# A change to a kernel

A Trainium2 kernel in raw Bass. Each change is traced through the code before it is run; then its result is given, and at the end why.

## The inputs

From the reference program:

~~~python
D_MODEL = 1024
BATCH = 1
SEQ = 256
DEPTH = 2
HEAD_DIM = 64
MLA_HEADS = 6
MLA_NOPE = 64
MLA_ROPE = 32
MLA_V = 64
MLA_QK = MLA_NOPE + MLA_ROPE
Q_LORA = 256
KV_LORA = 128
SWA_HEADS = 6
SWA_KV_HEADS = 2
SWA_GROUP = SWA_HEADS // SWA_KV_HEADS
WINDOW = 128
SB_HEADS = 4
BLOCK = 128
NUM_BUCKETS = 32
MAX_DISTANCE = 128
D_FF = 2816
ROPE_THETA = 10000.0
EPS = 1e-6
MLA_WIDTH = MLA_HEADS * MLA_V
SWA_WIDTH = SWA_HEADS * HEAD_DIM
SB_WIDTH = SB_HEADS * HEAD_DIM
D_MIX = MLA_WIDTH + SWA_WIDTH + SB_WIDTH
IN_SIZES = (Q_LORA, KV_LORA, MLA_ROPE,
            SWA_HEADS * HEAD_DIM, SWA_KV_HEADS * HEAD_DIM, SWA_KV_HEADS * HEAD_DIM,
            3 * SB_HEADS * HEAD_DIM)
D_IN = Q_LORA + KV_LORA + MLA_ROPE + (SWA_HEADS + 2 * SWA_KV_HEADS) * HEAD_DIM + 3 * SB_HEADS * HEAD_DIM
RET_HEADS = D_MODEL // 128
RET_QK_DIM = 64
RET_V_DIM = 128
RET_QK = RET_HEADS * RET_QK_DIM
RET_V = RET_HEADS * RET_V_DIM
CHUNK = 128
ROPE_BASE = 10000.0
POOL_WINDOWS = (2, 4, 8, 16)
def setup_inputs(seed=0):
    out = dict(first_inputs(seed))
    for name, value in second_inputs(seed + 1).items():
        if name != "x":
            out[name + "_2"] = value
    return out
def setup_inputs(seed=0):
    import zlib
    import numpy as np
    out = dict(_drawn_inputs(seed))
    spreads = {}
    factors = {'q_a_norm': 4.73,
     'mla_q_norm': 5.117,
     'mla_k_norm': 5.285,
     'swa_q_norm': 4.613,
     'swa_k_norm': 5.065,
     'sinks': 8.0,
     'b_ada_2': 4.198,
     'norm1_2': 8.0,
     'pool_scale_2': 3.045,
     'norm2_2': 7.736,
     'final_norm_2': 2.843}
    for name, (base, spread) in spreads.items():
        noise = np.random.default_rng([zlib.crc32(name.encode()), seed]).standard_normal(out[name].shape)
        drawn = base * np.exp(spread * noise) if base else spread * noise
        out[name] = __import__('jax').numpy.asarray(drawn.astype(out[name].dtype))
    for name, factor in factors.items():
        out[name] = (out[name] * factor).astype(out[name].dtype)
    return out
~~~

## The kernel

This version passes the check below. Parts that the changes do not touch are left out, as marked.

~~~python
from contextlib import ExitStack
import math
import numpy as np
import concourse.bass as bass
from concourse import mybir
F32 = mybir.dt.float32
F32R = mybir.dt.float32r
I32 = mybir.dt.int32
BF16 = mybir.dt.bfloat16
ALU = mybir.AluOpType
ACT = mybir.ActivationFunctionType
AX = mybir.AxisListType.X
P = 128
SEQ = 256
NT = SEQ // P
D = 1024
KD = D // P
# ... lines 18 to 37 left out
RH, RQK, RV = 8, 64, 128
POOLW = (2, 4, 8, 16)
D_IN2 = 2 * RH * RQK + 2 * RH * RV + 512 + 2 * D
SLOT = 1024
RING = 6
# ... lines 43 to 80 left out
C2_DECAY, C2_POOL = 0, RH * 256
C2_END = C2_POOL + 4 * 384
A_T = 0
A_S = 3072
# ... lines 85 to 106 left out
def constants():
# ... lines 108 to 126 left out
    ang = (np.arange(SEQ, dtype=np.float32)[:, None] * f[None, :]).astype(np.float64).reshape(NT, P, half)
# ... lines 128 to 130 left out
    q = np.arange(SEQ)[None, :]
    for h in range(RH):
        g = np.log1p(-(2.0 ** (-5.0 - h)))
        d = q - row
        c2[:, C2_DECAY + 256 * h:C2_DECAY + 256 * (h + 1)] = np.where(d >= 0, np.exp(g * np.maximum(d, 0)), 0.0) * RQK ** -0.5
    for n, w in enumerate(POOLW):
        t = np.arange(SEQ)
        m = ((t[:, None] <= t[None, :]) & (t[None, :] - t[:, None] < w)) / np.minimum(t + 1.0, w)[None, :] - np.eye(SEQ)
# ... lines 139 to 148 left out
TRB = (6, 7, 4, 5)
TRX_FFN = (6, 7, 0, 1)
TRX_MID = (6, 7, 4, 5)
# ... lines 152 to 156 left out
TRB_MERGED = (4, 6, 5, 7)
QK_BANKS = (4, 5, 2, 3, 4, 5)
STICK_BANKS = (0, 1)
VALUE_BANKS = (6, 7)
OUT_ROWS = (0, 1, 2, 6, 7, 3, 4, 5)
OUT_GROUPS = (((0, 1), 4), ((2, 6), 5), ((7,), 4), ((3, 4), 5), ((5,), 6))
# ... lines 163 to 169 stand in the diff
        eng.wait_ge(sem, value)
def build(nc, A, out):
    with ExitStack() as ctx:
# ... lines 173 to 175 left out
        def S(name):
            if name not in sems:
                sems[name] = ctx.enter_context(nc.semaphore(name))
            return sems[name]
        raw = sb("weights_raw", [P, RING, SLOT])
        whi = sb("weights_hi", [P, RING, SLOT], F32R)
        wlo = sb("weights_lo", [P, RING, SLOT], F32R)
        hhi = sb("hT_hi", [P, KD, SEQ], F32R)
        hlo = sb("hT_lo", [P, KD, SEQ], F32R)
        ahi = sb("actT_hi", [P, 2, 2, SEQ], F32R)
        alo = sb("actT_lo", [P, 2, 2, SEQ], F32R)
# ... lines 187 to 204 left out
        kvhi = sb("latent_kv_hi", [P, 1, SEQ], F32R)
        kvlo = sb("latent_kv_lo", [P, 1, SEQ], F32R)
# ... lines 207 to 213 left out
        bank = [ctx.enter_context(nc.psum_tensor(f"bank{i}", [P, 512], F32)) for i in range(8)]
# ... lines 215 to 232 left out
        pos_q = ar(A_BIAS + 2, SEQ).bitcast(I32)
# ... lines 234 to 236 left out
        posf_i, posf_q = ar(A_BIAS + 352, 2), ar(A_BIAS + 354, SEQ)
# ... lines 238 to 247 left out
        mlaT = ar(A_T, 12 * SEQ).rearrange("p (h n) -> p h n", h=12)
        pairT = ar(A_T2, 9 * SEQ).rearrange("p (h n) -> p h n", h=9)
# ... lines 250 to 255 left out
        sc_t = ar(A_S, 768).rearrange("p (r n) -> p r n", r=2)
        pt_t = ar(A_S + 768, 768).rearrange("p (r n) -> p r n", r=2)
        qk2 = ar(A_QK2, 2048).rearrange("p (t n) -> p t n", t=NT)
        v2 = ar(A_V2, 2048).rearrange("p (t n) -> p t n", t=NT)
# ... lines 260 to 265 stand in the diff
            return w[:, (n + g) % RING, 256:768]
        n = RING
        phases = []
# ... lines 269 to 296 left out
        def x_group(g, i):
            t, c0, w = X_GROUPS[g]
            return hf[:, i % 2, 0:P * w].rearrange("p (k n) -> p k n", k=w), (slice(c0, c0 + w), slice(P * t, P * (t + 1)))
# ... lines 300 to 302 left out
        def parts_at(tiles, c, w):
            return tiles[c // 2][:, c % 2:c % 2 + w, :].rearrange("p k n -> p (k n)")
        def hT_tiles(tile, dst0):
            return [tile[:, dst0 + c:dst0 + c + 2, :] for c in range(0, KD - dst0, 2)]
        def latent(c):
            src = bank[c // 2][:, 256 * (c % 2):256 * (c % 2 + 1)]
# ... lines 309 to 334 left out
        def _(sp):
# ... lines 336 to 339 left out
            def gu_strip(n0, w, col):
                for h in range(2):
                    n = n0 + 2 * h
                    slot = n % RING
                    sp.wait_ge(S("lo_done"), n - RING + 2)
                    for half in range(2):
                        src = w.rearrange("(k p) (s n) -> p k s n", p=P, s=2)[:, 4 * h:4 * h + 4, half, col:col + 256]
                        dst = raw[:, slot:slot + 2, :].rearrange("p u (k s n) -> p (u k) s n", k=2, s=2)[:, :, half, :]
                        sp.dma_start(dst, src).then_inc(S(f"w_loaded{slot // 2}"), 16)
            def rows_pair(n, w, k0):
                slot = n % RING
                sp.wait_ge(S("lo_done"), n - RING + 2)
                for u in range(2):
                    src = w[k0 + u * P:k0 + (u + 1) * P, :]
                    sp.dma_start(raw[:, slot + u, :], src).then_inc(S(f"w_loaded{slot // 2}"), 16)
            def strip_pairs(n0, w, k_chunks, col, width):
                wv = w.rearrange("(k p) n -> p k n", p=P)
                for u in range(k_chunks // 2):
                    nn = n0 + u
                    if u % 2 == 0:
                        sp.wait_ge(S("lo_done"), nn - RING + 2)
                    dst = raw[:, nn % RING, 0:2 * width].rearrange("p (k n) -> p k n", k=2)
                    sp.dma_start(dst, wv[:, 2 * u:2 * u + 2, col:col + width]).then_inc(S(f"w_loaded{nn % RING // 2}"), 16)
            for kind, n0, a in phases:
# ... lines 364 to 375 left out
                elif kind == "mid1":
                    l = a["l"]
                    strip_pairs(n0, A["w_in"][l], KD, 0, 512)
                    if l > 0:
# ... lines 380 to 382 left out
                        for dst, src in ((gq96[:, 0, :], "mla_q_norm"), (gq96[:, 1, :], "mla_k_norm"),
                                         (gw64[:, 0, :], "swa_q_norm"), (gw64[:, 1, :], "swa_k_norm"), (sink[:, :], "sinks")):
                            sp.dma_start(dst, A[src][l].partition_broadcast(P)).then_inc(S("gains_loaded"), 16)
                    strip_pairs(n0 + 4, A["w_in"][l], KD, 512, 512)
                    nn = n0 + 8
                    sp.wait_ge(S("lo_done"), nn - RING + 2)
# ... lines 389 to 393 left out
                    sp.wait_ge(S("lo_done"), nn - RING + 2)
# ... lines 395 to 399 left out
                    for k in range(0, KD, 2):
                        nn = n0 + 20 + k
                        slot = nn % RING
                        sp.wait_ge(S("lo_done"), nn - RING + 2)
# ... lines 404 to 406 left out
                else:
# ... lines 408 to 410 left out
                    for k in range(0, KD, 2):
                        if k == 4:
                            nn = n0 + 48
                            sp.wait_ge(S("lo_done"), nn - RING + 2)
# ... lines 415 to 523 left out
        def _(act):
# ... lines 525 to 529 left out
            def hi(slot, width, loaded, free):
                act.wait_ge(S(f"w_loaded{slot // 2}"), loaded)
                act.wait_ge(S("mm_done"), free)
                nc.scalar.activation(whi[:, slot, 0:width], raw[:, slot, 0:width], ACT.Copy).then_inc(S("hi_done"), 1)
# ... lines 534 to 566 left out
            def x_hi(g):
                src, at = x_group(g, tr[0])
                x_is_scaled(act, o_n[0], g)
                nc.scalar.activation(hhi[:, at[0], at[1]], src, ACT.Copy).then_inc(S("hhi_done"), 1)
# ... lines 571 to 599 left out
            def split_groups(chunks, scale=None, products=None, banks=TRB, tiles=None):
                for c in range(0, chunks, 2):
                    if products is None:
                        turned[0] += 1
                        act.wait_ge(S("tr_ready"), turned[0])
                    else:
                        act.wait_ge(S("mm_done"), products + c // 2)
                    w = min(2, chunks - c)
                    to, src = parts_at(tiles or hT_tiles(hhi, 0), c, w), bank[banks[c // 2]][:, 0:SEQ * w]
                    if scale is None:
                        ins = nc.scalar.activation(to, src, ACT.Copy)
                    else:
                        for k in range(w):
                            part = slice(SEQ * k, SEQ * (k + 1))
                            ins = nc.scalar.activation(to[:, part], src[:, part], ACT.Copy, scale=scale[:, c + k:c + k + 1])
                    ins.then_inc(S("hhi_done"), 1)
                    tr[0] += 1
# ... lines 617 to 631 left out
            def first_phase(a):
# ... lines 633 to 650 left out
                for dst, src in ((gq96[:, 0, :], "mla_q_norm"), (gq96[:, 1, :], "mla_k_norm"),
                                 (gw64[:, 0, :], "swa_q_norm"), (gw64[:, 1, :], "swa_k_norm"), (sink[:, :], "sinks")):
                    act.dma_start(dst, A[src][0].partition_broadcast(P)).then_inc(S("gains_loaded"), 16)
            norm_stage(1, None)
            for kind, n0, a in phases:
# ... lines 656 to 660 left out
                if kind == "ffn":
                    f = ffn_n[0]
                    ffn_n[0] += 1
                    def silu(j, end):
                        act.wait_ge(S("mm_done"), end)
# ... lines 666 to 668 left out
                    def act_hi(j, used):
                        act.wait_ge(S("actT_ready"), STRIPS * f + j + 1)
                        act.wait_ge(S("mm_done"), used)
# ... lines 672 to 695 left out
                elif kind == "mid1":
# ... lines 697 to 699 left out
                    def take(c0, c1, b, end):
                        act.wait_ge(S("mm_done"), end)
# ... lines 702 to 717 left out
                    for c in range(3):
                        act.wait_ge(S("latT_ready"), 2 * m + 1 + c // 2)
                        src, to, _ = latent(c)
# ... lines 721 to 728 left out
                    act.wait_ge(S("mm_done"), n0 + 10)
# ... lines 730 to 738 left out
                    act.wait_ge(S("mm_done"), n0 + 12)
# ... lines 740 to 768 left out
                    def qk_copy(g):
                        act.wait_ge(S("qkT_ready"), 6 * m + g + 1)
                        to, src = qk_turned(g)
                        scale = stat[0:MQK, S_GC + l:S_GC + l + 1] if g < 3 else 1.0
                        nc.scalar.activation(to, src, ACT.Copy, scale=scale).then_inc(S("qkT_copied_act"), 1)
# ... lines 774 to 809 left out
                    def out_hi(g):
                        act.wait_ge(S("outT_ready"), 5 * m + g + 1)
                        for i in range(len(OUT_GROUPS[g][0])):
                            c, src = out_part(g, i)
# ... lines 814 to 837 left out
                else:
# ... lines 839 to 841 left out
                    def strip(s):
                        act.wait_ge(S("mm_done"), n0 + 4 * s + 4)
                        b = bank[STRIP_BANKS[s]]
                        if s in (4, 5):
                            for t in range(NT):
                                ins = nc.scalar.activation(ret[:, t, 512 * (s - 4):512 * (s - 3)], bank[STRIP_BANKS[s] + t][:, :], ACT.Silu)
                            ins.then_inc(S("strip2_copied0"), 1)
                        elif s >= 7:
                            if s == 7:
                                act.wait_ge(S("ret_pv"), RH * (m + 1))
                            for t in range(NT):
                                ins = nc.scalar.activation(gates[:, t, 512 * (s - 7):512 * (s - 6)], bank[STRIP_BANKS[s] + t][:, :], ACT.Sigmoid)
                            ins.then_inc(S("strip2_copied0"), 1)
                        else:
                            dst = {0: qk2[:, 0, 0:512], 1: qk2[:, 0, 512:1024], 2: v2[:, 0, 0:512], 3: v2[:, 0, 512:1024], 6: p2[:, 0, :]}[s]
                            nc.scalar.activation(dst, b[:, :], ACT.Copy).then_inc(S("strip2_copied0"), 1)
# ... lines 858 to 860 left out
                    if m == 0:
                        act.dma_start(con2, A["con2"]).then_inc(S("const2_loaded"), 16)
                    for s in range(8):
                        if s >= 1:
                            split_strip(s)
                            strip(s - 1)
                        if s == 1:
                            gate_rows(1.0)
                        if s == 4:
                            for g in (1, 3):
                                act.wait_ge(S("qkT2_ready"), 4 * m + g + 1)
                                nc.scalar.activation(qkT2[:, 2 * g:2 * g + 2, :].rearrange("p h n -> p (h n)"), bank[6 + g % 2][:, :], ACT.Copy)\
# ... lines 873 to 875 left out
                    act.wait_ge(S("ret_pv"), RH * (m + 1))
# ... lines 877 to 880 left out
                    ins.then_inc(S("sqr_ready"), 1)
                    rms_sqrt("ret_ms", stat[:, 8:24])
                    for u in range(34, 36):
# ... lines 884 to 892 stand in the diff
                            .then_inc(S("phi_done"), 1)
                    hi_static(n0 + 48, 256)
                    hi_static(n0 + 49, 256)
                    for u in range(50, 54):
                        hi_static(n0 + u, SLOT)
                    split_groups(4, vec[:, V_PS + 4 * l:V_PS + 4 * l + 4], products=n0 + 49)
                    for u in range(54, 62):
                        hi_static(n0 + u, SLOT)
                    split_groups(KD, banks=TRB_MERGED)
                    for u in range(4, 8):
                        hi_static(n0 + 58 + u, SLOT)
                    prefetch(n0 + UNITS_MID2)
            norm_stage(o_n[0] + 1, None)
        @block.vector
        def _(dve):
# ... lines 908 to 913 left out
            def lo(slot, width, ready):
                dve.wait_ge(S("hi_done"), ready)
                V.tensor_tensor(wlo[:, slot, 0:width], raw[:, slot, 0:width], whi[:, slot, 0:width].bitcast(F32),
                                ALU.subtract).then_inc(S("lo_done"), 1)
            def lo_static(n, width):
                lo(n % RING, width, n + 1)
            V.memset(stat[:, 84:88], 0.0).then_inc(S("lo_done"), RING)
            V.memset(stat[:, 88:92], 0.0).then_inc(S("mm_done"), RING)
# ... lines 922 to 937 left out
            def mod_store(chunk):
                dve.wait_ge(S("mod_summed"), chunk + 1)
                at = slice(8 * chunk, 8 * (chunk + 1))
# ... lines 941 to 964 left out
            def rope(tiles, cos, sin, heads, half, sem):
# ... lines 966 to 1003 left out
            def x_low(g):
                src, at = x_group(g, tr[0] + g)
                x_is_scaled(dve, scales[0], g)
                dve.wait_ge(S("hhi_done"), tr[0] + g + 1)
                V.tensor_tensor(hlo[:, at[0], at[1]], src, hhi[:, at[0], at[1]].bitcast(F32), ALU.subtract).then_inc(S("hlo_done"), 1)
# ... lines 1009 to 1011 left out
            def split_groups(chunks, scale=None, by_pe=True, banks=TRB, tiles=(None, None)):
                for c in range(0, chunks, 2):
                    w = min(2, chunks - c)
                    hi, to = (parts_at(tiles[i] or hT_tiles((hhi, hlo)[i], 0), c, w) for i in range(2))
                    src = bank[banks[c // 2]][:, 0:SEQ * w]
                    dve.wait_ge(S("hhi_done"), tr[0] + 1)
                    if scale is None:
                        ins = V.tensor_tensor(to, src, hi.bitcast(F32), ALU.subtract)
                    else:
                        for k in range(w):
                            part = slice(SEQ * k, SEQ * (k + 1))
                            ins = V.scalar_tensor_tensor(to[:, part], src[:, part], scale[:, c + k:c + k + 1], hi[:, part].bitcast(F32), ALU.mult, ALU.subtract)
                    ins.then_inc(S("hlo_done"), 1)
                    tr[0] += 1
                    turned[0] += by_pe
            def x_gated(k, end, t, h):
                if t == 1 and h == 1:
                    dve.wait_ge(S("mm_done"), end)
# ... lines 1030 to 1037 left out
            def boundary(k, end, after, ready):
                if after is not None:
# ... lines 1040 to 1042 left out
                    banks = TRX_FFN if after[0] == "ffn" else TRX_MID
# ... lines 1044 to 1103 left out
            for kind, n0, a in phases:
# ... lines 1105 to 1123 left out
                if kind == "ffn":
# ... lines 1125 to 1133 left out
                    def act_lo(j):
                        dve.wait_ge(S("ahi_done"), STRIPS * f + j + 1)
                        V.tensor_tensor(alo[:, j % 2].rearrange("p k n -> p (k n)"), bank[ATB][:, :],
                                        ahi[:, j % 2].rearrange("p k n -> p (k n)").bitcast(F32), ALU.subtract).then_inc(S("alo_done"), 1)
# ... lines 1138 to 1157 left out
                elif kind == "mid1":
# ... lines 1159 to 1161 left out
                    def take(c0, c1, b, end):
                        dve.wait_ge(S("mm_done"), end)
# ... lines 1164 to 1192 left out
                    for c in range(3):
                        dve.wait_ge(S("lat_hi"), 2 * m + 1 + c // 2)
                        src, hi, to = latent(c)
# ... lines 1196 to 1201 left out
                    dve.wait_ge(S("mm_done"), n0 + 10)
# ... lines 1203 to 1206 left out
                    dve.wait_ge(S("mm_done"), n0 + 12)
# ... lines 1208 to 1254 left out
                    def qk_copy(g):
                        dve.wait_ge(S("qkT_ready"), 6 * m + g + 1)
                        to, src = qk_turned(g)
# ... lines 1258 to 1341 left out
                    def out_lo(g):
                        dve.wait_ge(S("out_hi"), 5 * m + g + 1)
                        for i in range(len(OUT_GROUPS[g][0])):
                            c, src = out_part(g, i)
                            ins = V.scalar_tensor_tensor(hlo[:, c, :], src, vec[:, V_ON + 8 * l + c:V_ON + 8 * l + c + 1],
                                                         hhi[:, c, :].bitcast(F32), ALU.mult, ALU.subtract)
# ... lines 1348 to 1371 left out
                else:
# ... lines 1373 to 1375 left out
                    def split_strip(s):
                        for u in range(4):
                            lo_static(n0 + 4 * s + u, SLOT)
                    def strip(s):
                        if s in (0, 1, 2, 3, 6):
# ... lines 1381 to 1389 stand in the diff
                            dve.wait_ge(S("strip2_copied1"), 5 * m + 2)
                            rp = [qk2[:, t, :].rearrange("p (h n) -> p h n", n=RQK) for t in range(NT)]
                            cs = [con[:, C_ROPE2 + 32 * t:C_ROPE2 + 32 * (t + 1)] for t in range(NT)]
                            sn = [con[:, C_ROPE2 + 64 + 32 * t:C_ROPE2 + 64 + 32 * (t + 1)] for t in range(NT)]
                            rope(rp, cs, sn, 16, 32, "rope2_done")
                        if s == 4:
                            for g in (0, 2):
# ... lines 1397 to 1412 stand in the diff
                    dve.wait_ge(S("sqr_ready"), m + 1)
                    rr = stat[:, 8:24].rearrange("p (t h) -> p t h", t=NT)
                    then(V.tensor_reduce(rr, sqr.rearrange("p t (h n) -> p t h n", n=RV), AX, ALU.add))
                    V.tensor_scalar(stat[:, 8:24], stat[:, 8:24], 1.0 / RV, EPS, ALU.mult, ALU.add).then_inc(S("ret_ms"), 1)
                    for t in range(NT):
                        for hh in range(2):
                            c = slice(512 * hh, 512 * (hh + 1))
                            ins = V.tensor_tensor(ret[:, t, c], ret[:, t, c], bank[2 * t + hh][:, :], ALU.mult)
                    ins.then_inc(S("ret_taken"), 1)
                    rooted("ret_ms", stat[:, 8:24])
                    for u in range(34, 36):
                        lo_static(n0 + u, SLOT)
                    dve.wait_ge(S("ret_taken"), m + 1)
                    rv = ret.rearrange("p t (h n) -> p t h n", n=RV)
                    for t in range(NT):
# ... lines 1428 to 1435 stand in the diff
                                        pool_parts(whi, n0 + 48, g).bitcast(F32), ALU.subtract)\
                            .then_inc(S("plo_done"), 1)
                    lo_static(n0 + 48, 256)
                    lo_static(n0 + 49, 256)
# ... lines 1440 to 1446 stand in the diff
                    for t in range(NT):
                        for h in range(2):
# ... lines 1449 to 1455 stand in the diff
                        if h == 0:
                            dve.wait_ge(S("pool_half"), m + 1)
                        else:
                            dve.wait_ge(S("mm_done"), n0 + 58)
                        c, cp = slice(512 * h, 512 * (h + 1)), slice(1024 + 512 * h, 1024 + 512 * (h + 1))
                        for t in range(NT):
# ... lines 1462 to 1468 stand in the diff
            dve.wait_ge(S("final_gain"), 16)
            for t in range(NT):
# ... lines 1471 to 1477 left out
        def _(pe):
            T = nc.tensor
            def products(o, c, t, wh, wl, start, stop, hi_=hhi, lo_=hlo):
                sh, sl = hi_[:, c, P * t:P * (t + 1)], lo_[:, c, P * t:P * (t + 1)]
                T.matmul(o, sh, wh, start=start, stop=False)
                T.matmul(o, sh, wl, start=False, stop=False)
                return T.matmul(o, sl, wh, start=False, stop=stop)
            def strip_unit(slot, ready, u, last, banks, width, hi_=hhi, lo_=hlo):
                pe.wait_ge(S("lo_done"), ready)
                for k in range(2):
                    wh = whi[:, slot, k * width:(k + 1) * width]
                    wl = wlo[:, slot, k * width:(k + 1) * width]
                    for t in range(NT):
                        ins = products(bank[banks[t]][:, 0:width], 2 * u + k, t, wh, wl, u == 0 and k == 0, last and k == 1, hi_, lo_)
                ins.then_inc(S("mm_done"), 1)
# ... lines 1493 to 1495 left out
            def rows_unit(slot, ready, c, first, last, hi_, lo_, first_bank=0):
                pe.wait_ge(S("lo_done"), ready)
                for t in range(NT):
                    for h in range(2):
                        wh = whi[:, slot, 512 * h:512 * (h + 1)]
                        wl = wlo[:, slot, 512 * h:512 * (h + 1)]
                        ins = products(bank[first_bank + 2 * t + h][:, :], c, t, wh, wl, first, last, hi_, lo_)
                ins.then_inc(S("mm_done"), 1)
            def last_rows(n, c, hi_, lo_):
                for t in range(NT):
                    for h in range(2):
                        for u in range(2):
                            if t == 0 and h == 0:
                                pe.wait_ge(S("lo_done"), n + u + 1)
                            wh = whi[:, (n + u) % RING, 512 * h:512 * (h + 1)]
                            wl = wlo[:, (n + u) % RING, 512 * h:512 * (h + 1)]
                            ins = products(bank[2 * t + h][:, :], c + u, t, wh, wl, False, u == 1, hi_, lo_)
                        if t == 0 or h == 0:
                            ins.then_inc(S("acc_done"), 1)
                ins.then_inc(S("mm_done"), 2)
            def mod_sum(chunk):
# ... lines 1517 to 1524 left out
                for j, (col, src) in enumerate(terms):
                    parts = src.rearrange("p (k r j) -> p r k j", r=4, j=32)
# ... lines 1527 to 1537 left out
            def bias_pass(q):
                pe.wait_ge(S("reached"), q + 1)
                need(pe, S("bias_taken"), q)
                for k in range(16):
                    for g in range(4):
                        r = slice(NBUCKET * g, NBUCKET * (g + 1))
                        ins = T.matmul(bank[4 + g][:, 3 * WH * k:3 * WH * (k + 1)], reached[q % 2][r, k, :], bparts[r].rearrange("p q h -> p (q h)"),
# ... lines 1545 to 1552 stand in the diff
                        for t in range(NT):
                            ins = T.transpose(bank[banks[c // 2]][:, 256 * (k - c) + P * t:256 * (k - c) + P * (t + 1)],
                                              src[:, t, P * k:P * (k + 1)], ident)
                    ins.then_inc(S("tr_ready"), 1)
                    tr[0] += 1
            def hT_ready(c):
                pe.wait_ge(S("hlo_done"), tr[0] - KD // 2 + c // 2 + 1)
# ... lines 1560 to 1564 left out
            def x_turn(t, banks):
                for h in range(2):
# ... lines 1567 to 1570 left out
                    for i in range(4):
                        k = 4 * h + i
                        ins = T.transpose(bank[banks[2 * t + h]][:, P * i:P * (i + 1)], xn[:, t, P * k:P * (k + 1)], ident)
                    ins.then_inc(S("tr_ready"), 1)
            def first_strip(n, banks, trx):
                for t in range(NT):
                    for u in range(4):
                        if t == 0:
                            if u == 3 and trx:
                                x_turn(1, trx)
                            pe.wait_ge(S("lo_done"), n + u + 1)
                        pe.wait_ge(S("hlo_done"), tr[0] + X_GROUP_OF[t][u] + 1)
                        for k in range(2):
                            wh = whi[:, (n + u) % RING, 512 * k:512 * (k + 1)]
                            wl = wlo[:, (n + u) % RING, 512 * k:512 * (k + 1)]
                            ins = products(bank[banks[t]][:, :], 2 * u + k, t, wh, wl, u == 0 and k == 0, u == 3 and k == 1)
                        if t == 1:
                            ins.then_inc(S("mm_done"), 1)
                tr[0] += len(X_GROUPS)
            for kind, n0, a in phases:
# ... lines 1591 to 1648 left out
                elif kind == "mid1":
# ... lines 1650 to 1677 left out
                    for u in range(2):
                        n = n0 + 10 + u
                        pe.wait_ge(S("lo_done"), n + 1)
                        for t in range(NT):
                            ins = products(bank[4 + 2 * u + t][:, 0:384], 0, t, whi[:, n % RING, 0:384], wlo[:, n % RING, 0:384], True, True, kvhi, kvlo)
                        ins.then_inc(S("mm_done"), 1)
# ... lines 1684 to 1691 left out
                    def head(h):
# ... lines 1693 to 1695 left out
                        r0 = 64 * (w % 2)
# ... lines 1697 to 1701 left out
                    for u in range(4):
                        n = n0 + 12 + u
                        strip_unit(n % RING, n + 1, u, u == 3, (2, 3), W_WIN)
                        if u == 1:
# ... lines 1706 to 1708 left out
                            for h in range(SH):
                                q, k, _ = head(12 + h)
                                T.matmul(bank[4 + h][:, 0:SEQ], k[:, 0:P], q, start=True, stop=True)
                                T.matmul(bank[4 + h][:, SEQ:384], k[:, P:SEQ], q[:, P:SEQ], start=True, stop=True).then_inc(S("sb_scores"), 1)
                    def qk_turn(g):
                        if g == 4:
                            pe.wait_ge(S("qkT_copied_dve"), 3 * m + 1)
                        if g == 5:
                            pe.wait_ge(S("qkT_copied_act"), 3 * m + 1)
                        for k in range(2):
                            for t in range(NT):
                                ins = T.transpose(bank[QK_BANKS[g]][0:MQK, 256 * k + P * t:256 * k + P * (t + 1)], qk1[:, t, 2 * g + k, :], ident)
                        ins.then_inc(S("qkT_ready"), 1)
# ... lines 1722 to 1748 left out
                    def pv(h, probs, sem):
# ... lines 1750 to 1754 left out
                        T.matmul(bank[b + 1][:, c], probs[:, 2 * P:3 * P], v[1], start=False, stop=True).then_inc(S(sem), 1)
# ... lines 1756 to 1771 left out
                    def out_half(u, h, first):
                        n = n0 + 20 + u
                        pe.wait_ge(S("lo_done"), n + 1)
                        for t in range(NT):
                            wh = whi[:, n % RING, 512 * h:512 * (h + 1)]
                            wl = wlo[:, n % RING, 512 * h:512 * (h + 1)]
                            ins = products(bank[2 * t + h][:, :], OUT_ROWS[u], t, wh, wl, first, False)
                        if h == 1:
                            ins.then_inc(S("mm_done"), 1)
                    pe.wait_ge(S("qkT_copied_dve"), 3 * (m + 1))
                    pe.wait_ge(S("qkT_copied_act"), 3 * (m + 1))
                    for i in range(13):
                        if i < 12:
# ... lines 1785 to 1794 left out
                            T.matmul(bank[i % 2][:, P:384], q[:, P:SEQ], k, start=True, stop=True).then_inc(S("scores_ready"), 1)
# ... lines 1796 to 1808 left out
                        if i >= 1:
# ... lines 1810 to 1813 left out
                            for j in range(3):
                                ins = T.transpose(bank[2 + h % 2][:, P * j:P * (j + 1)], sc_t[:, h % 2, P * j:P * (j + 1)], ident)
# ... lines 1816 to 1835 left out
                    rows_unit(n % RING, n + 1, OUT_ROWS[2], False, False, hhi, hlo)
# ... lines 1837 to 1840 left out
                    for u in range(3, 6):
                        n = n0 + 20 + u
                        pe.wait_ge(S("out_lo"), 5 * m + (2, 3, 4)[u - 3])
                        rows_unit(n % RING, n + 1, OUT_ROWS[u], False, False, hhi, hlo)
                    pe.wait_ge(S("out_lo"), 5 * m + 5)
                    last_rows(n0 + 26, OUT_ROWS[6], hhi, hlo)
                else:
                    m = mid2_n[0]
                    mid2_n[0] += 1
                    by_dve = [0, 1, 2, 3, 6]
                    def copied(s):
# ... lines 1852 to 1863 stand in the diff
                    for s in range(1, 4):
# ... lines 1865 to 1871 stand in the diff
                            for t in range(NT):
# ... lines 1873 to 1905 stand in the diff
                        b, c0 = bank[6 + g // 2], 256 * (g % 2)
                        w = con2[:, C2_POOL + 384 * g:C2_POOL + 384 * (g + 1)]
                        s0, s1 = (p2[:, t, P * g:P * (g + 1)] for t in range(NT))
# ... lines 1909 to 1911 left out
                        if g % 2:
                            ins.then_inc(S("pool_ready"), 1)
                    copied(10)
# ... lines 1915 to 1921 stand in the diff
                        n = n0 + 48 + u
                        pe.wait_ge(S("lo_done"), n + 1)
                        for k in range(2):
                            o = bank[TRB[u]][:, 256 * k:256 * (k + 1)]
                            wh, wl = (w[:, n % RING, P * k:P * (k + 1)] for w in (whi, wlo))
                            p_hi, p_lo = (pool_parts(w, n0 + 48, u)[:, 256 * k:256 * (k + 1)] for w in (whi, wlo))
                            T.matmul(o, wh, p_hi, start=True, stop=False)
                            T.matmul(o, wh, p_lo, start=False, stop=False)
                            ins = T.matmul(o, wl, p_hi, start=False, stop=True)
                        ins.then_inc(S("mm_done"), 1)
# ... lines 1932 to 1951 stand in the diff
                            for i in range(4):
                                k, t = 2 * g + i // 2, i % 2
# ... lines 1954 to 1961 stand in the diff
                            merged(1)
                        pe.wait_ge(S("hlo_done"), split + u // 2)
                        rows_unit(n % RING, n + 1, u, u == 0, False, hhi, hlo)
                    pe.wait_ge(S("hlo_done"), split + 3)
                    last_rows(n0 + 64, 6, hhi, hlo)
INPUTS = ["x", "c", "positions", "rel_bias", "norm_g", "w_mod", "b_mod", "w_ffn1_gu", "w_ffn1_down", "w_in", "q_a_norm",
          "kv_a_norm", "w_uq", "w_ukv", "mla_q_norm", "mla_k_norm", "swa_q_norm", "swa_k_norm", "sinks", "out_norm",
          "w_out", "w_ffn2_gu", "w_ffn2_down", "c_2", "w_ada_2", "b_ada_2", "norm1_2", "w_in_2", "w_ret_o_2",
          "w_pool_grp_2", "pool_scale_2", "w_pool_o_2", "w_out_2", "norm2_2", "w_ffn_in_2", "w_ffn_out_2", "final_norm_2"]
# ... lines 1971 to 1996 left out
def kernel(**inputs):
# ... lines 1998 to 2001 left out
    con, con2 = constants()
# ... lines 2003 to 2005 left out
    for name, a in list(laid.items()) + [("con", con), ("con2", con2)]:
# ... lines 2007 to 2013 left out
~~~

## The check

Each version is built for the chip and then run in the instruction-level simulator with its race detector on. The run must end, and the outputs must be finite and agree with the reference within bounds. A version can fail by a data race, a semaphore race, a deadlock, NaN or inf, wrong values, a read of memory that it has not written, or a refusal by the build. The simulator fills memory that was never written with NaN and refuses most reads of bytes that still belong to an earlier tile.

## Change 1, to the kernel above

~~~diff
--- before.py
+++ after.py
@@ -163,7 +163,9 @@
 V_GQ, V_GK = 366, 368
 S_MIX, S_NSQ, S_GC = 60, 66, 82
 S_WROOT, S_WTMP, S_MROOT, S_MTMP = 96, 112, 128, 132
-STRIP_BANKS = [2 * (s % 3) for s in range(7)] + [4, 6, 0, 2]
+STRIP_BANKS = [0, 2, 4, 0, 2, 0, 4, 4, 6, 0, 2]
+STRIP_AFTER = {3: 0, 4: 1, 5: 3, 6: 2, 7: 6}
+SCORE_BANKS = (6, 7, 6, 7, 4, 5, 6, 7)
 PREFETCH = 4
 def need(eng, sem, value):
     if not isinstance(value, int) or value > 0:
@@ -260,6 +262,7 @@
         gates = ar(A_QK2, 4096).rearrange("p (t n) -> p t n", t=NT)
         ret = ar(A_RET, 2048).rearrange("p (t n) -> p t n", t=NT)
         p2 = ar(A_P2, 1024).rearrange("p (t n) -> p t n", t=NT)
+        aT = [w[:, :, :, :].rearrange("p a b n -> p (a b) n") for w in (ahi, alo)]
         qkT2 = ar(A_T, 2048).rearrange("p (h n) -> p h n", h=8)
         con2 = ar(A_C2, C2_END)
         def pool_parts(w, n, g):
@@ -884,9 +887,11 @@
                         hi_static(n0 + u, SLOT)
                     for s in range(9, 12):
                         strip(s - 2)
+                        if s == 11:
+                            split_groups(4, tiles=[ahi[:, 0], ahi[:, 1]])
                         split_strip(s)
                     strip(10)
-                    split_groups(KD)
+                    split_groups(4, banks=TRB[2:4], tiles=hT_tiles(hhi, 4))
                     for g in range(2):
                         act.wait_ge(S("pool_ready"), 2 * m + g + 1)
                         nc.scalar.activation(pool_parts(whi, n0 + 48, g), bank[6 + g][:, :], ACT.Copy)\
@@ -1381,9 +1386,23 @@
                             dve.wait_ge(S("mm_done"), n0 + 4 * s + 4)
                             dst = {0: qk2[:, 1, 0:512], 1: qk2[:, 1, 512:1024], 2: v2[:, 1, 0:512], 3: v2[:, 1, 512:1024], 6: p2[:, 1, :]}[s]
                             V.tensor_copy(dst, bank[STRIP_BANKS[s] + 1][:, :]).then_inc(S("strip2_copied1"), 1)
+                    def probs(h):
+                        k = RH * m + h
+                        dve.wait_ge(S("ret_scores"), k + 1)
+                        if h >= 2:
+                            dve.wait_ge(S("ret_pv"), k - 1)
+                        dec = con2[:, C2_DECAY + 256 * h:C2_DECAY + 256 * (h + 1)]
+                        b = bank[SCORE_BANKS[h]]
+                        V.tensor_tensor(sc_t[:, h % 2, 0:256], b[:, 0:256], dec, ALU.mult)
+                        V.tensor_tensor(sc_t[:, h % 2, 256:384], b[:, 256:384], dec[:, 0:P], ALU.mult).then_inc(S("ret_probs"), 1)
                     for s in range(8):
                         if s >= 1:
                             split_strip(s)
+                            if s == 7:
+                                if m == 0:
+                                    dve.wait_ge(S("const2_loaded"), 16)
+                                probs(0)
+                                probs(1)
                             strip(s - 1)
                         if s == 2:
                             dve.wait_ge(S("strip2_copied0"), 11 * m + 2)
@@ -1397,16 +1416,8 @@
                                 dve.wait_ge(S("qkT2_ready"), 4 * m + g + 1)
                                 V.tensor_copy(qkT2[:, 2 * g:2 * g + 2, :].rearrange("p h n -> p (h n)"), bank[6 + g % 2][:, :])\
                                     .then_inc(S("qkT2_copied_dve"), 1)
-                    if m == 0:
-                        dve.wait_ge(S("const2_loaded"), 16)
-                    for h in range(RH):
-                        k = RH * m + h
-                        dve.wait_ge(S("ret_scores"), k + 1)
-                        if h >= 2:
-                            dve.wait_ge(S("ret_pv"), k - 1)
-                        dec = con2[:, C2_DECAY + 256 * h:C2_DECAY + 256 * (h + 1)]
-                        V.tensor_tensor(sc_t[:, h % 2, 0:256], bank[6 + h % 2][:, 0:256], dec, ALU.mult)
-                        V.tensor_tensor(sc_t[:, h % 2, 256:384], bank[6 + h % 2][:, 256:384], dec[:, 0:P], ALU.mult).then_inc(S("ret_probs"), 1)
+                    for h in range(2, RH):
+                        probs(h)
                     for u in range(32, 34):
                         lo_static(n0 + u, SLOT)
                     sqr = ar(A_T, 2048).rearrange("p (t n) -> p t n", t=NT)
@@ -1428,8 +1439,10 @@
                         ins = V.tensor_tensor(rv[:, t], rv[:, t], rr[:, t].unsqueeze(2).broadcast_to([P, RH, RV]), ALU.mult)
                     ins.then_inc(S("ret_ready"), 1)
                     for s in range(9, 12):
+                        if s == 11:
+                            split_groups(4, tiles=[[w[:, 0], w[:, 1]] for w in (ahi, alo)])
                         split_strip(s)
-                    split_groups(KD)
+                    split_groups(4, banks=TRB[2:4], tiles=[hT_tiles(w, 4) for w in (hhi, hlo)])
                     for g in range(2):
                         dve.wait_ge(S("phi_done"), 2 * m + g + 1)
                         V.tensor_tensor(pool_parts(wlo, n0 + 48, g), bank[6 + g][:, :],
@@ -1440,7 +1453,7 @@
                     for u in range(50, 54):
                         lo_static(n0 + u, SLOT)
                     split_groups(4, vec[:, V_PS + 4 * l:V_PS + 4 * l + 4], by_pe=False)
-                    for u in range(54, 56):
+                    for u in range(54, 58):
                         lo_static(n0 + u, SLOT)
                     dve.wait_ge(S("strip2_copied0"), 11 * (m + 1))
                     dve.wait_ge(S("mm_done"), n0 + 54)
@@ -1449,7 +1462,7 @@
                             c = slice(512 * h, 512 * (h + 1))
                             ins = V.tensor_tensor(gates[:, t, c], gates[:, t, c], bank[2 * t + h][:, :], ALU.mult)
                     ins.then_inc(S("ret_gated"), 1)
-                    for u in range(56, 62):
+                    for u in range(58, 60):
                         lo_static(n0 + u, SLOT)
                     dve.wait_ge(S("ret_gated"), m + 1)
                     for h in range(2):
@@ -1462,7 +1475,11 @@
                             ins = V.tensor_tensor(gates[:, t, cp], gates[:, t, cp], bank[4 + 2 * t + h][:, :], ALU.mult)
                         then(ins)
                         V.tensor_tensor(gates[:, :, c], gates[:, :, c], gates[:, :, cp], ALU.add).then_inc(S("merged_ready"), 1)
+                        if h == 0:
+                            lo_static(n0 + 60, SLOT)
                         split_groups(KD // 2, banks=TRB_MERGED[2 * h:2 * h + 2], tiles=[hT_tiles(w, 4 * h) for w in (hhi, hlo)])
+                        if h == 0:
+                            lo_static(n0 + 61, SLOT)
                     for u in range(4, 8):
                         lo_static(n0 + 58 + u, SLOT)
                     boundary(phase[0], end, after, 2 if kind == "ffn" else 0)
@@ -1545,8 +1562,8 @@
                                        start=True, stop=True)
                 ins.then_inc(S("bias_summed"), 1)
             tr = [0]
-            def transposes(src, chunks, banks=TRB, halves=None):
-                for c in range(0, chunks, 2):
+            def transposes(src, chunks, banks=TRB, halves=None, first=0):
+                for c in range(first, chunks, 2):
                     if halves is not None and c % 4 == 0:
                         halves(c // 4)
                     for k in range(c, min(c + 2, chunks)):
@@ -1852,12 +1869,12 @@
                         pe.wait_ge(S("strip2_copied0"), 11 * m + s + 1)
                         if s in by_dve:
                             pe.wait_ge(S("strip2_copied1"), 5 * m + by_dve.index(s) + 1)
-                    def strip(s):
-                        if 3 <= s < 7:
-                            copied(s - 3)
+                    def strip(s, u0=0, u1=4):
+                        if u0 == 0 and s in STRIP_AFTER:
+                            copied(STRIP_AFTER[s])
                         if s == 9:
                             pe.wait_ge(S("ret_taken"), m + 1)
-                        for u in range(4):
+                        for u in range(u0, u1):
                             n = n0 + 4 * s + u
                             strip_unit(n % RING, n + 1, u, u == 3, (STRIP_BANKS[s], STRIP_BANKS[s] + 1), 512)
                     gate_turn(a["mod"] + 2, a["mod"] + 3)
@@ -1865,7 +1882,7 @@
                         strip(s)
                     pe.wait_ge(S("rope2_done"), m + 1)
                     pe.wait_ge(S("gate_copied"), ph[0])
-                    for g in range(4):
+                    def qk_turn(g):
                         if g >= 2:
                             pe.wait_ge(S("qkT2_copied_act" if g % 2 else "qkT2_copied_dve"), 2 * m + 1)
                         for k in range(2):
@@ -1873,33 +1890,57 @@
                                 j = 2 * g + k
                                 ins = T.transpose(bank[6 + g % 2][:, 256 * k + P * t:256 * k + P * (t + 1)], qk2[:, t, P * j:P * (j + 1)], ident)
                         ins.then_inc(S("qkT2_ready"), 1)
-                    for s in range(4, 7):
-                        strip(s)
-                    copied(6)
+                    def scores(i):
+                        r0 = 64 * (i % 2)
+                        q, k = qkT2[r0:r0 + 64, i // 2, :], qkT2[r0:r0 + 64, 4 + i // 2, :]
+                        b = bank[SCORE_BANKS[i]]
+                        if i >= 4:
+                            pe.wait_ge(S("ret_probs"), RH * m + i - 3)
+                        T.matmul(b[:, 0:SEQ], k[:, 0:P], q, start=True, stop=True)
+                        T.matmul(b[:, SEQ:384], k[:, P:SEQ], q[:, P:SEQ], start=True, stop=True).then_inc(S("ret_scores"), 1)
+                    def values(h):
+                        pe.wait_ge(S("ret_probs"), RH * m + h + 1)
+                        pr = sc_t[:, h % 2, :]
+                        c = slice(RV * (h % 4), RV * (h % 4 + 1))
+                        v0, v1 = (v2[:, t, RV * h:RV * (h + 1)] for t in range(NT))
+                        T.matmul(bank[h // 4][:, c], pr[:, 0:P], v0, start=True, stop=True)
+                        T.matmul(bank[2 + h // 4][:, c], pr[:, P:2 * P], v0, start=True, stop=False)
+                        T.matmul(bank[2 + h // 4][:, c], pr[:, 2 * P:3 * P], v1, start=False, stop=True).then_inc(S("ret_pv"), 1)
+                    qk_turn(0)
+                    qk_turn(1)
+                    strip(4, 0, 2)
+                    qk_turn(2)
+                    qk_turn(3)
+                    strip(4, 2, 4)
+                    strip(5)
+                    strip(6, 0, 3)
                     pe.wait_ge(S("qkT2_copied_dve"), 2 * (m + 1))
                     pe.wait_ge(S("qkT2_copied_act"), 2 * (m + 1))
-                    for i in range(RH + 1):
-                        if i < RH:
-                            r0 = 64 * (i % 2)
-                            q, k = qkT2[r0:r0 + 64, i // 2, :], qkT2[r0:r0 + 64, 4 + i // 2, :]
-                            if i >= 2:
-                                pe.wait_ge(S("ret_probs"), RH * m + i - 1)
-                            T.matmul(bank[6 + i % 2][:, 0:SEQ], k[:, 0:P], q, start=True, stop=True)
-                            T.matmul(bank[6 + i % 2][:, SEQ:384], k[:, P:SEQ], q[:, P:SEQ], start=True, stop=True).then_inc(S("ret_scores"), 1)
-                        if i >= 1:
-                            h = i - 1
-                            pe.wait_ge(S("ret_probs"), RH * m + h + 1)
-                            pr = sc_t[:, h % 2, :]
-                            c = slice(RV * (h % 4), RV * (h % 4 + 1))
-                            v0, v1 = (v2[:, t, RV * h:RV * (h + 1)] for t in range(NT))
-                            T.matmul(bank[h // 4][:, c], pr[:, 0:P], v0, start=True, stop=True)
-                            T.matmul(bank[2 + h // 4][:, c], pr[:, P:2 * P], v0, start=True, stop=False)
-                            T.matmul(bank[2 + h // 4][:, c], pr[:, 2 * P:3 * P], v1, start=False, stop=True).then_inc(S("ret_pv"), 1)
-                    for s in range(7, 11):
+                    scores(0)
+                    scores(1)
+                    strip(6, 3, 4)
+                    copied(5)
+                    values(0)
+                    pe.wait_ge(S("ret_probs"), RH * m + 2)
+                    scores(2)
+                    scores(3)
+                    values(1)
+                    copied(6)
+                    scores(4)
+                    scores(5)
+                    values(2)
+                    values(3)
+                    scores(6)
+                    scores(7)
+                    for h in range(4, RH):
+                        values(h)
+                    for s in range(7, 10):
                         strip(s)
+                    copied(8)
                     pe.wait_ge(S("ret_ready"), m + 1)
-                    copied(8)
-                    transposes(ret, KD)
+                    transposes(ret, 4)
+                    strip(10)
+                    transposes(ret, KD, first=4)
                     ret_groups = tr[0]
                     pe.wait_ge(S("hlo_done"), ret_groups - 2)
                     for g in range(4):
@@ -1915,7 +1956,7 @@
                     def ret_units(k0, k1, n):
                         for k in range(k0, k1):
                             pe.wait_ge(S("hlo_done"), ret_groups - KD // 2 + k // 2 + 1)
-                            rows_unit((n + k) % RING, n + k + 1, k, k == 0, k == 7, hhi, hlo)
+                            rows_unit((n + k) % RING, n + k + 1, k, k == 0, k == 7, *(aT if k < 4 else (hhi, hlo)))
                     ret_units(0, 4, n0 + 44)
                     pe.wait_ge(S("plo_done"), 2 * (m + 1))
                     for u in range(2):
@@ -1932,20 +1973,18 @@
                         tr[0] += 1
                     ret_units(4, 8, n0 + 46)
                     pe.wait_ge(S("hlo_done"), tr[0])
-                    for u in range(2):
+                    def pool_rows(u, h):
                         n = n0 + 54 + u
-                        rows_unit(n % RING, n + 1, u, u == 0, False, hhi, hlo, first_bank=4)
-                    pe.wait_ge(S("lo_done"), n0 + 58)
-                    for h in range(2):
-                        for u in (2, 3):
-                            n = n0 + 54 + u
-                            wh = whi[:, n % RING, 512 * h:512 * (h + 1)]
-                            wl = wlo[:, n % RING, 512 * h:512 * (h + 1)]
-                            for t in range(NT):
-                                ins = products(bank[4 + 2 * t + h][:, :], u, t, wh, wl, False, u == 3)
                         if h == 0:
+                            pe.wait_ge(S("lo_done"), n + 1)
+                        wh = whi[:, n % RING, 512 * h:512 * (h + 1)]
+                        wl = wlo[:, n % RING, 512 * h:512 * (h + 1)]
+                        for t in range(NT):
+                            ins = products(bank[4 + 2 * t + h][:, :], u, t, wh, wl, u == 0, u == 3)
+                        if h == 1:
+                            ins.then_inc(S("mm_done"), 1)
+                        elif u == 3:
                             ins.then_inc(S("pool_half"), 1)
-                    ins.then_inc(S("mm_done"), 2)
                     def merged(half):
                         pe.wait_ge(S("merged_ready"), 2 * m + half + 1)
                         for g in (2 * half, 2 * half + 1):
@@ -1954,8 +1993,13 @@
                                 ins = T.transpose(bank[TRB_MERGED[g]][:, P * i:P * (i + 1)], gates[:, t, P * k:P * (k + 1)], ident)
                             ins.then_inc(S("tr_ready"), 1)
                             tr[0] += 1
+                    for u in range(4):
+                        pool_rows(u, 0)
+                    for u in range(3):
+                        pool_rows(u, 1)
                     merged(0)
                     split = tr[0] - 1
+                    pool_rows(3, 1)
                     for u in range(6):
                         n = n0 + 58 + u
                         if u == 2:
~~~

### Trace

1. The hunks in order:
 - Constants: `STRIP_BANKS` becomes 0,2,4,0,2,0,4,4,6,0,2. `STRIP_AFTER` and `SCORE_BANKS` are new.
 - `aT`: views of `ahi`/`alo` as four chunks.
 - ACT: the first four ret chunks split into `ahi` before `split_strip(11)`; the last four go to `hhi` 4..7 from banks 4,5.
 - DVE: `probs(h)`; heads 0,1 move inside the s=7 trip, the rest follow the loop.
 - DVE: matching `alo`/`hlo` splits.
 - DVE: lo units regrouped as 54..57, 58..59, 60, 61.
 - PE `transposes` gains `first`; `strip` gains `u0,u1`.
 - PE: turns and scores 0,1 are interleaved with strips 4 to 6, and the values are interleaved with the later scores after strip 6; ret transposes go around strip 10.
 - PE: `ret_units` reads `aT` for k<4.
 - PE: `pool_rows(u,h)` replaces the pool-output code, and `merged(0)` moves before `pool_rows(3, 1)`.

2. Strip banks. Strip 3 reuses bank 0 after `copied(0)`, strip 4 bank 2 after `copied(1)`, strip 5 bank 0 after `copied(3)`, strip 6 bank 4 after `copied(2)`. Strip 7 reuses 4,5 after strip 6 and scores 4,5; `values(4)` and `values(5)` wait for `ret_probs` 5 and 6, so those score readers are finished. Strip 8 takes 6,7 after `values(7)`. Strip 9 waits for `ret_taken`. Each reuse has a wait.

3. Partial strips. `strip(4, 0, 2)` starts with u=0 and `strip(4, 2, 4)` continues with start false. The turns between write banks 6,7, outside the open groups in 2,3. Units 16 and 17 need DVE's `split_strip(4)`, which precedes its qk copies in the s=4 trip. Turns 2,3 wait for one copy from each engine. ACT's `strip(3)` needs `mm_done` n0+16, already issued. No cycle.

4. Can DVE's early `probs(0)` block strip 6? DVE runs `split_strip(7)`, units 28..31, first. Unit 31 reuses the slot of unit 25, and PE issues `strip(6, 0, 3)`, units 24..26, before scores. Scores 0,1 are issued next, then unit 27, whose lo came from the s=6 trip. DVE then passes both probs and copies strip 6. PE's `copied(6)` comes after `values(1)`, and DVE does strip 6 before `probs(2)`. It drains.

5. Score banks. Head 2 reuses bank 6 after `ret_probs` 2. Heads 4,5 take 4,5 after `copied(6)`. Head 6 reuses bank 6 with wait 8m+3, so `probs(2)` has read it; head 7 waits for 8m+4. `sc_t` half h%2 is refilled after `ret_pv` 8m+h-1, which is head h-2's value product. `values(0)` writes banks 0 and 2 after `copied(5)`, an ACT count of 6, which covers strips 4 and 5. `v2` was covered by `copied(3)`. This closes.

6. Ret splits. `transposes(ret, 4)` writes 6,7 after `copied(8)` and `ret_ready`; strip 10 uses 2,3; the remaining chunks use 4,5. ACT writes `ahi[:, 0]` and `ahi[:, 1]`, so strip 10 may still read `hhi`. The second split on ACT follows `strip(10)`, which waits for `mm_done` n0+44, so `hhi` 4..7 is no longer being read. `hT_tiles(hhi, 4)` gives [4:6] and [6:8]. Four groups in all match `ret_groups`, and `ret_units` takes chunk k<4 from `aT`, the shape [P, 4, 256]. Other users of `ahi` in the omitted lines cannot be judged.

7. Ring at the pool output. Units 54..57 have lo before PE's four `pool_rows(u, 0)`. The hi of unit 60 needs unit 54 released, which `pool_rows(0, 1)` does through `mm_done`; unit 61 needs unit 55, released by `pool_rows(1, 1)`. Both precede `merged(0)`. DVE's `lo_static(n0 + 60, SLOT)` follows `merged_ready`, so PE is not held by it. No deadlock. `mm_done` still totals four for the four units.

8. Pool banks: h=0 uses 4 and 6, h=1 uses 5 and 7. DVE reads 4,6 after `pool_half` while PE writes 5,7. `merged(0)` transposes into `TRB_MERGED` 4 and 6 after `merged_ready`, once DVE has read them. The banks are ordered.

9. What of the SBUF operand? `pool_rows(u, h)` calls `products(bank[4 + 2 * t + h][:, :], u, t, wh, wl, u == 0, u == 3)`, whose defaults are `hi_=hhi, lo_=hlo`. Those chunks 0..3 are the scaled pool activations, written by `split_groups(4, vec[...], products=n0 + 49)` with default tiles. So `pool_rows(3, 1)` reads `hhi[:, 3]` and `hlo[:, 3]`.

10. The next writer on ACT is `split_groups(KD, banks=TRB_MERGED)`, again with default `hT_tiles(hhi, 0)`. Its c=0 group writes `hhi` 0,1 and its c=2 group writes `hhi` 2,3. The only wait per group is `act.wait_ge(S("tr_ready"), turned[0])`. Before it ACT has passed `hi_static` for unit 61, which needs unit 55 consumed, `mm_done` n0+56. That says nothing about unit 57.

11. PE order is now `pool_rows(0..2, 1)`, `merged(0)`, `pool_rows(3, 1)`. `merged(0)` raises `tr_ready` twice, at g=0 and g=1. The second raise admits ACT's c=2 group. PE then issues twelve matmuls of `pool_rows(3, 1)`, the stationary operand being `hhi[:, 3]` or `hlo[:, 3]`, while ACT overwrites `hhi[:, 2:4]` with merged data. The Trainium skill's overview says the engines run in parallel and are ordered only by semaphores.

12. Could another wait close it? DVE's wait for `mm_done` n0+58 belongs to h=1 of its loop, after the h=0 split. ACT does not pass through it before c=2; the needed `tr_ready` comes from `merged(0)`. DVE's h=0 split writes `hlo[:, 2:4]` after `hhi_done`, also without a wait on unit 57. In the removed order, all pool matmuls were issued before `merged(0)`, so its increments covered them. Chunks 0..2 remain covered by `pool_rows(0..2, 1)` preceding it.

13. Weighing: strips, scores, ring and ret splits close. The unordered pair is PE's read of `hhi`/`hlo` chunk 3 in `pool_rows(3, 1)` against the merged splits of ACT and DVE. It exists on every schedule, since no semaphore joins them. Altered values could follow, but the forecast is that the race detector reports the unordered access first.

Verdict before the run: it fails with a data race (chance of passing: 4 in 100).

### Result

The version failed with a data race.

~~~text
RaceCondition: Single-core race (core 0)
WRITE(hT_hi) without proper synchronization with prior op READ(hT_hi) which is PE instruction #5877, but this WRITE is only synchronized with PE instructions through #5875.
Prior Instruction I-15460 :  PE Matmult out=[dt.float32@bank5_set:[[512, 128], [1, 512]]] in=[dt.float32r@weights_lo_set+5632:[[6144, 128], [1, 512]], dt.float32r@hT_hi_set+768:[[2048, 128], [1, 128]]] start_tensor_calc=False stop_tensor_calc=False tile_size=(128, 128) tile_position=(0, 0) 
Current Instruction I-3869 : ACT Activation wait:S[tr_ready]>=34 out=[dt.float32r@hT_hi_set+512:[[2048, 128], [1, 512]]] in=[dt.float32@bank6_set:[[512, 128], [1, 512]], 0, 1, 0] func=ActivationFunctionType.Copy  update:S[hhi_done]++1
~~~

## Trying a fix

Steps 9 to 12 found this. The WRITE is ACT's c=2 group into `hhi[:, 2:4]` (offset 512, 512 elements), after `tr_ready` 34. The READ, PE #5877 into bank 5, is `pool_rows(3, 1)` on chunk 3 (offset 768). That wait covers PE only through #5875.

~~~diff
--- before.py
+++ after.py
@@ -1989,4 +1989,6 @@
                         pe.wait_ge(S("merged_ready"), 2 * m + half + 1)
                         for g in (2 * half, 2 * half + 1):
+                            if g == 1:
+                                pool_rows(3, 1)
                             for i in range(4):
                                 k, t = 2 * g + i // 2, i % 2
@@ -2000,5 +2002,4 @@
                     merged(0)
                     split = tr[0] - 1
-                    pool_rows(3, 1)
                     for u in range(6):
                         n = n0 + 58 + u
~~~

The second `tr_ready` of `merged(0)` now follows `pool_rows(3, 1)`, so it covers the reads of chunk 3 for ACT, and through `hhi_done` for DVE. The first admits only chunks 0 and 1, whose readers are already issued. `pool_rows(3, 1)` has no wait at h=1, `mm_done` still reaches n0+58, and `split` is unchanged, so no deadlock is added. The remaining risk is a hidden race, perhaps over `ahi` in left-out lines. Chance of passing: 87 in 100.

The patched version passed the check.

The check found no second fault behind the race; the run was on the simulator, not a chip. The patch cures the fault. It gives up a part of the change: the g=1 transposes no longer precede `pool_rows(3, 1)`, so of the merged splits only the c=0 group can still run beside its matmuls.

## Why change 1 failed

The deciding rule comes from the code and the message: a semaphore covers only PE work issued up to its increment. In the kernel before the change, all pool-output matmuls preceded `merged(0)`, so the same split was safe.

A chip is exposed too. The Trainium skill's architecture page calls unsynchronised concurrent access to the same memory a real hazard. No chip run shows whether the values come out wrong there.

The trace in hindsight. The forecast was right. Steps 9 to 12 decided it: default operands, the ACT split gated only by `tr_ready`, and PE's new order. Step 11 is false in "twelve matmuls of `pool_rows(3, 1)`": two values of t times three products give six. The conclusion stands.

Step 12's DVE overwrite of `hlo[:, 2:4]` is a second pair of the same fault. The message does not name it. The patched version orders it as well, because DVE's group waits for `hhi_done`, which ACT raises after the later `tr_ready`.

Step 6 left other users of `ahi` open because of omitted lines. The patched version keeps those writes and passed, which settles that doubt for the simulator only.

To carry over. When PE work is moved behind a transpose whose semaphore releases another engine, list the SBUF operands of the moved matmuls, default arguments included. Check that the released engine does not overwrite them before some wait of its own, direct or through another engine, covers those matmuls.
